# A change to a kernel

A Trainium2 kernel in Tile for eight cores. Each change is traced through the code before it is run; then its result is given, and at the end why.

## The inputs

From the reference program:

~~~python
D_MODEL = 1024
BATCH = 1
SEQ = 256
DEPTH = 1
HG_HEADS = 4
HG_DK = 128
HG_DV = 128
HG_W = HG_HEADS * HG_DV
HG_CHUNK = 64
HG_F_MIN = 1e-6
DA_HEADS = 4
DA_DQK = 64
DA_DV = 2 * DA_DQK
DA_W = DA_HEADS * DA_DV
DA_QBLOCK = 128
MASK_VALUE = -1e30
RW_HEADS = 8
RW_DH = 64
RW_W = RW_HEADS * RW_DH
RW_LORA_W = 64
RW_LORA_A = 64
RW_LORA_G = 128
RW_IN_SIZES = (RW_W, RW_W, RW_W, RW_LORA_W, RW_LORA_A, RW_LORA_G)
RW_IN_W = 1792
RW_GN_EPS = 64e-5
IN_SIZES = (HG_HEADS * HG_DK, HG_HEADS * HG_DK, HG_W, HG_W,
            DA_HEADS * 2 * DA_DQK, DA_HEADS * 2 * DA_DQK, DA_W, RW_IN_W)
IN_W = 5376
N_BRANCH = 3
MIX_W = HG_W + DA_W + RW_W
N_EXPERTS = 16
N_GROUPS = 4
EXPERTS_PER_GROUP = 4
TOP_K = 2
D_EXPERT = 512
ALPHA = (2.0 * DEPTH) ** 0.25
BETA = (8.0 * DEPTH) ** -0.25
LN_EPS = 1e-5
RMS_EPS = 1e-6
kernel_name = "hybrid_hgrn2_diffattn_rwkv7_groupmoe_deepnorm"
_drawn_inputs = setup_float32
def setup_float32(seed: int = 0) -> dict:
    key = jax.random.key(0)
    ks = iter(jax.random.split(key, 40))
    L, D = DEPTH, D_MODEL
    def nrm(shape, std):
        return std * jax.random.normal(next(ks), shape, jnp.float32)
    return {
        "x": nrm((BATCH, SEQ, D), 1.0),
        "c": nrm((BATCH, D), 1.0),
        "w_ada": nrm((L, D, 6 * D), 0.5 * D ** -0.5),
        "b_ada": nrm((L, 6 * D), 0.02),
        "w_in": nrm((L, D, IN_W), D ** -0.5),
        "hg_lb_logits": nrm((L, HG_HEADS * HG_DK), 1.0),
        "hg_norm_g": 1.0 + nrm((L, HG_DV), 0.02),
        "da_lambda": nrm((L, 4, DA_DQK), 0.1),
        "da_subln_g": 1.0 + nrm((L, DA_DV), 0.02),
        "rw_mu": jax.random.uniform(next(ks), (L, RW_IN_W), jnp.float32),
        "rw_w0": -1.0 + nrm((L, RW_W), 0.5),
        "rw_w_up": nrm((L, RW_LORA_W, RW_W), 0.1),
        "rw_a0": nrm((L, RW_W), 0.1),
        "rw_a_up": nrm((L, RW_LORA_A, RW_W), RW_LORA_A ** -0.5),
        "rw_g_up": nrm((L, RW_LORA_G, RW_W), RW_LORA_G ** -0.5),
        "rw_k_k": 0.85 + nrm((L, RW_W), 0.02),
        "rw_k_a": 1.0 + nrm((L, RW_W), 0.02),
        "rw_r_k": nrm((L, RW_HEADS, RW_DH), 0.1),
        "rw_gn_g": 1.0 + nrm((L, RW_W), 0.02),
        "rw_gn_b": nrm((L, RW_W), 0.02),
        "w_merge": nrm((L, N_BRANCH, D, D), D ** -0.5),
        "b_merge": nrm((L, N_BRANCH, D), 0.02),
        "w_branch": nrm((L, MIX_W, D), BETA * HG_W ** -0.5),
        "w_out": nrm((L, D, D), BETA * D ** -0.5),
        "ln_g": 1.0 + nrm((L, 2, D), 0.02),
        "ln_b": nrm((L, 2, D), 0.02),
        "w_router": nrm((D, N_EXPERTS), D ** -0.5),
        "router_bias": nrm((N_EXPERTS,), 0.01),
        "w_exp_gate": nrm((L, N_EXPERTS, D, D_EXPERT), D ** -0.5),
        "w_exp_up": nrm((L, N_EXPERTS, D, D_EXPERT), D ** -0.5),
        "w_exp_down": nrm((L, N_EXPERTS, D_EXPERT, D), BETA * D_EXPERT ** -0.5),
    }
def setup_float32(seed=0):
    import zlib
    import numpy as np
    out = dict(_drawn_inputs(seed))
    spreads = {}
    factors = {'hg_norm_g': 3.818,
     'da_lambda': 2.688,
     'da_subln_g': 3.991,
     'rw_k_k': 8.0,
     'rw_k_a': 3.735,
     'rw_gn_g': 8.0,
     'rw_gn_b': 8.0,
     'b_merge': 4.056}
    for name, (base, spread) in spreads.items():
        noise = np.random.default_rng([zlib.crc32(name.encode()), seed]).standard_normal(out[name].shape)
        drawn = base * np.exp(spread * noise) if base else spread * noise
        out[name] = __import__('jax').numpy.asarray(drawn.astype(out[name].dtype))
    for name, factor in factors.items():
        out[name] = (out[name] * factor).astype(out[name].dtype)
    return out
def setup_inputs():
    return {k: jnp.asarray(v).astype(jnp.bfloat16) for k, v in setup_float32(0).items()}
~~~

## The kernel

This version passes the check below. Parts that the changes do not touch are left out, as marked.

~~~python
import ml_dtypes
import numpy as np
import concourse.bass as bass
from concourse import mybir
BF = mybir.dt.bfloat16
F32 = mybir.dt.float32
F16 = mybir.dt.float16
ALU = mybir.AluOpType
ACTF = mybir.ActivationFunctionType
AX = mybir.AxisListType
GROUP = [list(range(8))]
ALPHA = 2.0 ** 0.25
KAPPA = float(np.exp(-0.5))
LEVELS = (64, 32, 16, 8, 4)
LN_EPS, RMS_EPS, GN_EPS, KK_EPS = 1e-5, 1e-6, 64e-5, 1e-12
NLF_MAX = float(-np.log(1e-6))
ECLIP = 1e15
ND = (6, 2)
FILL_ROUNDS = (1,)
def input_shard_spec():
    a8 = ("core_a", "core_b", "hbm")
    return {
# ... lines 23 to 68 left out
def kernel(tc, ins, outs):
    nc = tc.nc
    V, S, G, T, SP = nc.vector, nc.scalar, nc.gpsimd, nc.tensor, nc.sync
# ... lines 72 to 75 left out
    def after(i, j):
        tc.add_manual_dep(i.ins, j.ins.name, dep, reason="pace")
    with (
        tc.sbuf_pool(name="sb", bufs=1) as sb,
        tc.tile_pool(name="psum", bufs=4, space=bass.MemoryType.PSUM) as ps,
        nc.allow_low_precision("bf16 activations"),
        nc.allow_non_contiguous_dma("weight slices"),
    ):
# ... lines 84 to 87 left out
        def hold(shape, dt, name):
            keep[name] = sb.tile(shape, dt, name=name)
        def st(shape, dt, name, tag=None):
            if name in keep:
                return keep[name]
            return pools[-1].tile(shape, dt, name=name, tag=tag or name)
# ... lines 94 to 107 left out
        def slab(shape, name, tag):
            return sb.tile(shape, BF, name=name, tag=tag)
        hold([128, 128], BF, "ones_bf")
        hold([128, 128], F32, "ones_f")
        hold([128, 512], BF, "fill")
        hold([128, 3, 256], F32, "gate")
# ... lines 114 to 127 left out
        def pw(shape, dt, name):
            return ps.tile(shape, dt, name=name, tag="pw", bufs=4)
        def ph(shape, dt, name):
            return ps.tile(shape, dt, name=name, tag="ph", bufs=2)
        def pd(shape, dt, name):
            return ps.tile(shape, dt, name=name, tag="pd", bufs=2)
        def load_table(set_id):
            return S.add_instruction(mybir.InstLoadActFuncSet(act_func_set_id=set_id, name=nc.get_next_instruction_name(), engine=S.engine, ins=[], outs=[]))
# ... lines 136 to 169 left out
        G.dma_start(out=s2[11:12, 0:64], in_=ins["rw_r_k"][0, :, :])
        pid = SP.partition_id()
        off256 = SP.snap(pid * 256)
        off512 = SP.snap(pid * 512)
        off128 = SP.snap((pid // 2) * 128)
        off64 = SP.snap(pid * 64)
        wav = ins["w_ada"][0].rearrange("(k p) c -> p k c", p=128)
        SP.dma_start(out=wada1, in_=wav[:, :, bass.ds(off256, 256)])
        SP.dma_start(out=xt[:, 0, :], in_=ins["x"][0, 0:128, :])
        pv = V.partition_id()
        hv = V.snap((pv % 2) * 128)
        win = ins["w_in"]
        def wslice(dst, base, n, off):
            return SP.dma_start(out=dst, in_=win[0, :, bass.ds(off + base, n)].rearrange("(k p) c -> p k c", p=128))
        SP.dma_start(out=s2[3:5, :], in_=ins["rw_mu"][0, 1536:1792].rearrange("(a p) -> a p", p=128))
        SP.dma_start(out=s2[5:6, :].rearrange("o (a q) -> o a q", a=2), in_=ins["rw_mu"][0:1, 0:1024].rearrange("o (a q) -> o a q", a=2)[:, :, bass.ds(off64, 64)])
        SP.dma_start(out=s2[6:7, 0:64], in_=ins["rw_mu"][0:1, bass.ds(off64 + 1024, 64)])
        SP.dma_start(out=w_lo[:], in_=win[0, :, 5120:5376].rearrange("(k p) c -> p k c", p=128))
        SP.dma_start(out=wup[0:64, 0, :], in_=ins["rw_w_up"][0])
        SP.dma_start(out=wup[64:128, 1, :], in_=ins["rw_a_up"][0])
        SP.dma_start(out=gup[:], in_=ins["rw_g_up"][0])
        SP.dma_start(out=s3[0:16, :], in_=ins["ln_g"][0].rearrange("a (k p) -> (a k) p", p=128))
        SP.dma_start(out=s3[16:32, :], in_=ins["ln_b"][0].rearrange("a (k p) -> (a k) p", p=128))
        ident = ctab[:, 0:128]
        hgmask = ctab[:, 128:896].rearrange("p (l t) -> p l t", l=6)
        m2 = ctab[:, 896:1152].rearrange("p (a t) -> p a t", a=2)
        ml = ctab[:, 1152:1280]
        rst = ctab[:, 1280:1536]
        ones_bf = st([128, 128], BF, "ones_bf")
        V.memset(ones_bf[:], 1.0)
        fill = st([128, 512], BF, "fill")
        V.memset(fill[:], 1.0)
        def warm(n, gate_inst=None):
            d_ = pw([128, 512], F32, "fill_ps")
            for q in range(n):
                i_ = T.matmul(d_[:], ones_bf[:], fill[:], start=True, stop=True)
                if gate_inst is not None and q == 0:
                    after(i_, gate_inst)
        warm(4)
        ones_f = st([128, 128], F32, "ones_f")
        G.memset(ones_f[:], 1.0)
        ident_f = st([128, 128], F32, "ident_f")
        V.tensor_copy(ident_f[:], ident)
        ident_h = st([128, 128], F16, "ident_h")
        G.tensor_copy(ident_h[:], ident)
        c_ps = pd([128, 8], BF, "c_ps")
        T.transpose(c_ps[:], s0[:], ident[0:8, 0:8])
        warm(3)
        cb_ps = pd([128, 48], BF, "cb_ps")
        T.transpose(cb_ps[:], s1[:], ident[0:48, 0:48])
        cc_ = st([128, 8], F32, "cc_")
        V.tensor_copy(cc_[:], c_ps[:])
        cb = st([128, 48], F32, "cb")
        ce = st([128, 8], F32, "ce")
        act(ce[:], c_ps[:], ACTF.Exp, scale=-1.0)
        V.tensor_scalar(ce[:], ce[:], ECLIP, 1.0, ALU.min, ALU.add)
        V.reciprocal(ce[:], ce[:])
        V.tensor_tensor(ce[:], cc_[:], ce[:], ALU.mult)
        csil = st([128, 8, 2], BF, "csil")
        V.tensor_copy(csil[:, :, 0], ce[:])
        i_ = V.tensor_tensor(csil[:, :, 1], ce[:], csil[:, :, 0], ALU.subtract)
        after(V.tensor_copy(cb[:], cb_ps[:]), i_)
        mod = st([128, 48], F32, "mod")
        modp = st([128, 48], F32, "modp")
        modl_inst = []
        modl_mm = [None]
        pe_gate = []
        def pe_late(i, first):
            if first and pe_gate:
                after(i, pe_gate[-1])
            return i
        def modulation(w, nj, base, name):
            m_ps = (pw if nj > 2 else pd)([128, nj, 2], F32, name + "_ps")
            for j in range(nj):
                for k in range(8):
                    modl_mm[0] = pe_late(T.matmul(m_ps[:, j, :], w[:, k, 128 * j:128 * j + 128], csil[:, k, :], start=k == 0, stop=k == 7), j + k == 0)
            ml_ = st([128, nj], F32, name + "_l")
            modl_inst.append(V.tensor_reduce(ml_[:], m_ps[:], AX.X, ALU.add))
            mr_ = st([128, 8, nj], F32, name + "_r")
            with tc.collective(replica_groups=GROUP, shared_outs=[mr_[:]], sems=1) as cc:
                (rv,) = cc.sems
                inc = cc.remote_dma_broadcast_einops(mr_[:], ml_[:], remote_sem=rv, repeat="R p f -> S p R f")
                cc.wait_inc(rv, inc, acquire=[mr_[:]])
            sl = slice(base, base + 8 * nj)
            V.tensor_tensor(mod[:, sl], mr_[:].rearrange("p r j -> p (r j)"), cb[:, base:base + 8 * nj], ALU.add)
            modl_inst.append(V.tensor_scalar(modp[:, sl], mod[:, sl], 1.0, None, ALU.add))
        xT = st([128, 8, 256], BF, "xT")
        modulation(wada1, 2, 0, "mod1")
        for kk in range(2):
            xp = pd([128, 4, 256], BF, "xp")
            for b in range(4):
                k = 4 * kk + b
                for a in range(2):
                    T.transpose(xp[:, b, 128 * a:128 * a + 128], xt[:, a, 128 * k:128 * k + 128], ident)
            (V.tensor_copy if kk % 2 else S.copy)(xT[:, 4 * kk:4 * kk + 4, :], xp[:])
        gated = [
            SP.dma_start(out=w_rk[:, :, 0, :], in_=win[0, :, bass.ds(off64 + 3584, 64)].rearrange("(k p) c -> p k c", p=128)),
            SP.dma_start(out=w_rk[:, :, 1, :], in_=win[0, :, bass.ds(off64 + 4096, 64)].rearrange("(k p) c -> p k c", p=128)),
            wslice(w_v, 4608, 64, off64),
            SP.dma_start(out=ctab[:, 128:], in_=common[:, 128:]),
            wslice(w_f, 512, 128, off128),
            wslice(w_q, 0, 128, off128),
            wslice(w_oiv[:, :, 0:128], 1536, 128, off128),
            wslice(w_oiv[:, :, 128:256], 1024, 128, off128),
            wslice(w_oiv[:, :, 256:384], 3072, 128, off128),
            SP.dma_start(out=ktab[:], in_=percore[bass.ds(pid, 1)].rearrange("o p c -> (o p) c")),
            wslice(w_dq, 2048, 128, off128),
            wslice(w_dk, 2560, 128, off128),
        ]
        gng = st([128, 64], BF, "gng")
        gnb = st([128, 64], BF, "gnb")
        hng = st([128, 128], BF, "hng")
        dsg = st([128, 128], BF, "dsg")
        dlm = st([128, 256], BF, "dlm")
        gated.append(SP.dma_start(out=wada2, in_=wav[:, :, bass.ds(off512 + 2048, 512)]))
        gated.append(SP.dma_start(out=gng[:], in_=ins["rw_gn_g"][0:1, :].to_broadcast([128, 64])))
        gated.append(SP.dma_start(out=gnb[:], in_=ins["rw_gn_b"][0:1, :].to_broadcast([128, 64])))
        gated.append(SP.dma_start(out=hng[:], in_=ins["hg_norm_g"][0:1, :].to_broadcast([128, 128])))
        gated.append(SP.dma_start(out=dsg[:], in_=ins["da_subln_g"][0:1, :].to_broadcast([128, 128])))
        gated.append(SP.dma_start(out=dlm[:], in_=ins["da_lambda"].rearrange("o a d -> o (a d)").to_broadcast([128, 256])))
        for g_ in gated:
            after(g_, modl_inst[0])
        pc = st([128, 48], F32, "pc")
        npc = st([128, 48], F32, "npc")
        hpc = st([128, 48], F32, "hpc")
        omp = st([128, 48], F32, "omp")
        s2_ps = pd([128, 12], BF, "s2_ps")
        T.transpose(s2_ps[:], s2[:], ident[0:12, 0:12])
        V.tensor_copy(pc[:, 32:44], s2_ps[:])
        V.tensor_scalar(npc[:, 32:44], pc[:, 32:44], -1.0, None, ALU.mult)
        V.tensor_scalar(hpc[:, 32:44], pc[:, 32:44], 0.5, None, ALU.mult)
        V.tensor_scalar(omp[:, 32:44], pc[:, 32:44], -1.0, 1.0, ALU.mult, ALU.add)
        warm(6)
        uh = st([128, 8, 386], F16, "uh")
        G.memset(uh[:, :, 128:130], 0.0)
        for k in range(8):
            dst = uh[:, k, 130:386]
            if k in (1, 4):
                act(dst, xT[:, k, :], ACTF.Identity, scale=modp[:, 8 + k:9 + k], bias=mod[:, k:k + 1])
            else:
                (G if k in (3, 6) else V).tensor_scalar(dst, xT[:, k, :], modp[:, 8 + k:9 + k], mod[:, k:k + 1], ALU.mult, ALU.add)
        own_inst = V.tensor_copy(uh[:, :, 0:128], uh[:, :, bass.ds(hv + 130, 128)])
        wm = st([128, 3, 8, 128], BF, "wm", "wm")
        last_g = SP.dma_start(out=wm[:], in_=ins["w_merge"][0].rearrange("b (k p) c -> p (b k) c", p=128))
        after(last_g, modl_inst[0])
        wb = st([128, 8, 128], BF, "wb")
        wbr = st([64, 8, 128], BF, "wbr")
        after(SP.dma_start(out=wb[:], in_=ins["w_branch"][0, 0:1024, :].rearrange("(k p) c -> p k c", p=128)), modl_inst[0])
        rwb = ins["w_branch"][0, 1024:1536, :].rearrange("(k p) c -> p k c", p=64)
        after(SP.dma_start(out=wbr[:], in_=rwb), modl_inst[0])
        wo = st([128, 8, 1024], BF, "wo")
        after(SP.dma_start(out=wo[:], in_=ins["w_out"][0].rearrange("(k p) c -> p k c", p=128)), modl_inst[0])
        wr = st([128, 8, 16], BF, "wr")
        after(SP.dma_start(out=wr[:], in_=ins["w_router"].rearrange("(k p) e -> p k e", p=128)), modl_inst[0])
        lnb2 = st([32, 1024], BF, "lnb2")
        after(SP.dma_start(out=lnb2[:], in_=ins["ln_b"][0, 1:2, :].to_broadcast([32, 1024])), modl_inst[0])
        rbias = st([128, 16], BF, "rbias")
        after(SP.dma_start(out=rbias[:], in_=ins["router_bias"].rearrange("(o e) -> o e", o=1).to_broadcast([128, 16])), modl_inst[0])
        wg = [st([128, 8, 512], BF, "wg0")[:], None]
        wu = [st([128, 8, 512], BF, "wu0")[:], None]
        def load_w(dst, nm, e):
            return SP.dma_start(out=dst, in_=ins[nm][0, e].rearrange("(k p) c -> p k c", p=128))
        xTo = st([128, 8, 32], F32, "xTo")
        after(V.tensor_scalar(xTo[:], xT[:, :, bass.ds(pv * 32, 32)], ALPHA, None, ALU.mult), own_inst)
        def mm8(o_, ws_, cols):
            for k in range(8):
                last = pe_late(T.matmul(o_, ws_[k], uh[:, k, cols], start=k == 0, stop=k == 7), k == 0)
                mm_all.append(last)
            return last
        mm_all = []
        proj_last = []
        def proj2(o_, w):
            for cols, half_ in ((slice(0, 128), 0), (slice(130, 258), 1)):
                mm8(o_[:, 128 * half_:128 * half_ + 128], [w[:, k, :] for k in range(8)], cols)
        def proj(w, m, cols, name, out=None):
            p_ = pw([m, 257], F32, name) if out is None else out
            proj_last.append(mm8(p_[:] if out is None else p_, [w[:, k, :] for k in range(8)], cols))
            return p_
        allc = slice(130, 386)
        shc = slice(129, 386)
        def shift(p_, m, col, name, dst):
            tmp = st([m, 256], F32, name + "_tmp")
            act(tmp[:], p_[:, 1:257], ACTF.Copy, scale=omp[0:m, col:col + 1])
            for lo, hi, d in dst:
                V.scalar_tensor_tensor(d, p_[lo:hi, 0:256], pc[lo:hi, col:col + 1], tmp[lo:hi, :], ALU.mult, ALU.add)
        wa_ps = proj(w_lo[:, :, 0:128], 128, shc, "wa_ps")
        waT = st([128, 256], F32, "waT")
        shift(wa_ps, 128, 35, "wa", [(0, 128, waT[:])])
        rk_ps = proj(w_rk.rearrange("p k a q -> p k (a q)"), 128, shc, "rk_ps")
        after(mm_all[8], mm_all[7])
        rT = st([64, 256], F32, "rT")
        kT = st([64, 256], F32, "kT")
        shift(rk_ps, 128, 37, "rk", [(0, 64, rT[:]), (64, 128, kT[:])])
        kkr = st([64, 256], F32, "kkr")
        V.tensor_scalar(kkr[:], kT[:], pc[0:64, 41:42], None, ALU.mult)
        kks = st([64, 256], F32, "kks")
        kks_inst = act(kks[:], kkr[:], ACTF.Square)
        ss_ps = pw([64, 256], F32, "ss_ps")
        ss_inst = T.matmul(ss_ps[:], ones_f[0:64, 0:64], kks[:], start=True, stop=True)
        act(waT[0:64, :], waT[0:64, :], ACTF.Tanh)
        ya_ps = pw([64, 2, 256], F32, "ya_ps")
        wupf = st([128, 2, 64], F32, "wupf")
        G.tensor_copy(wupf[:], wup[:])
        gupf = st([128, 64], F32, "gupf")
        G.tensor_copy(gupf[:], gup[:])
        T.matmul(ya_ps[:, 0, :], wupf[:, 0, :], waT[:], start=True, stop=True)
        T.matmul(ya_ps[:, 1, :], wupf[:, 1, :], waT[:], start=True, stop=True)
        ya = st([64, 2, 256], F32, "ya")
        v_ps = proj(w_v, 64, shc, "v_ps")
        vT = st([64, 256], F32, "vT")
        shift(v_ps, 64, 38, "v", [(0, 64, vT[:])])
        gd_ps = proj(w_lo[:, :, 128:256], 128, shc, "gd_ps")
        gdT = st([128, 256], F32, "gdT")
        shift(gd_ps, 128, 36, "gd", [(0, 128, gdT[:])])
        act(ya[:, 0, :], ya_ps[:, 0, :], ACTF.Tanh, bias=hpc[0:64, 39:40], scale=0.5)
        ya_last = act(ya[:, 1, :], ya_ps[:, 1, :], ACTF.Tanh, bias=hpc[0:64, 40:41], scale=0.5)
        V.tensor_scalar(ya[:, 0, :], ya[:, 0, :], 0.5, 0.5, ALU.mult, ALU.add)
        sy, sa = ya[:, 0, :], ya[:, 1, :]
        cd = st([64, 256], F32, "cd")
        V.tensor_tensor_scan(cd[:], rst[0:64, :], sy, 0.0, ALU.mult, ALU.add)
        V.tensor_scalar(ya[:, 1, :], ya[:, 1, :], 0.5, 0.5, ALU.mult, ALU.add)
        dd = st([64, 2, 2, 128], F32, "dd")
        cd3 = cd[:].rearrange("p (c t) -> p c t", c=2)
        V.tensor_tensor(dd[:, 0], cd3, cd3[:, :, 63:64].to_broadcast([64, 2, 128]), ALU.subtract)
        V.tensor_tensor(dd[:, 1].rearrange("p c t -> p (c t)"), dd[:, 0].rearrange("p c t -> p (c t)"), sy, ALU.subtract)
        log_table = load_table(6)
        after(log_table, ya_last)
        after(log_table, kks_inst)
        en = st([64, 256], F32, "en")
        act(en[:], dd[:, 0].rearrange("p c t -> p (c t)"), ACTF.Exp, scale=KAPPA)
        ee = st([64, 2, 256], F32, "ee")
        act(ee[:, 1, :], dd[:, 1].rearrange("p c t -> p (c t)"), ACTF.Exp, scale=-KAPPA)
        ee_inst = act(ee[:, 0, :], dd[:, 0].rearrange("p c t -> p (c t)"), ACTF.Exp, scale=-KAPPA)
        pe_gate.append(ss_inst)
        rn = st([64, 256], F32, "rn")
        V.tensor_scalar(rn[:], ss_ps[:], KK_EPS, None, ALU.max)
        after(act(rn[:], rn[:], ACTF.Ln), log_table)
        rn_inst = act(rn[:], rn[:], ACTF.Exp, scale=-0.5)
        kk_ = st([64, 256], F32, "kk_")
        V.tensor_tensor(kk_[:], kkr[:], rn[:], ALU.mult)
        kka = st([64, 256], F32, "kka")
        V.tensor_tensor(kka[:], kk_[:], sa, ALU.mult)
        ka = st([64, 256], F32, "ka")
        G.tensor_scalar(ka[:], sa, pc[0:64, 42:43], omp[0:64, 42:43], ALU.mult, ALU.add)
        k2 = st([64, 256], F32, "k2")
        G.tensor_tensor(k2[:], kT[:], ka[:], ALU.mult)
        ar = st([64, 2, 2, 128], F32, "ar")
        bk = st([64, 2, 256], F32, "bk")
        V.scalar_tensor_tensor(bk[:, 0, :], kka[:], -1.0, en[:], ALU.mult, ALU.mult)
        V.tensor_tensor(ar[:, :, 0, :], kk_[:].rearrange("p (c t) -> p c t", c=2), ee[:, 1, :].rearrange("p (c t) -> p c t", c=2), ALU.mult)
        ar_inst = V.tensor_tensor(ar[:, :, 1, :], rT[:].rearrange("p (c t) -> p c t", c=2), ee[:, 0, :].rearrange("p (c t) -> p c t", c=2), ALU.mult)
        V.tensor_tensor(bk[:, 1, :], k2[:], en[:], ALU.mult)
        rkk = st([64, 256], F32, "rkk")
        G.tensor_tensor(rkk[:], rT[:], k2[:], ALU.mult)
        vtok = st([128, 4, 64], F32, "vtok")
        tv_ps = pd([128, 2, 64], F32, "tv_ps")
        for c in range(2):
            T.transpose(tv_ps[:, c, :], vT[:, 128 * c:128 * c + 128], ident_f[0:64, 0:64])
        after(S.copy(vtok[:, 0:2, :], tv_ps[:]), log_table)
        sgb = st([128, 256], F32, "sgb")
        after(act(sgb[:], gdT[:], ACTF.Exp, scale=-1.0), rn_inst)
        V.tensor_scalar(sgb[:], sgb[:], ECLIP, 1.0, ALU.min, ALU.add)
        act(sgb[:], sgb[:], ACTF.Ln)
        act(sgb[:], sgb[:], ACTF.Exp, scale=-1.0)
        ownf = slice(0, 256)
        own = slice(0, 128)
        z_ps = ph([128, 256], F32, "z_ps")
        proj2(z_ps, w_f)
        ze = st([128, 256], F32, "ze")
        after(act(ze[:], z_ps[:], ACTF.Exp, scale=-1.0), ee_inst)
        V.tensor_scalar(ze[:], ze[:], ECLIP, 1.0, ALU.min, ALU.add)
        act(ze[:], ze[:], ACTF.Ln)
        hk = st([128, 256], F32, "hk")
        act(hk[:], ze[:], ACTF.Exp, scale=-1.0)
        hkb = st([128, 256], F32, "hkb")
        V.tensor_scalar(hkb[:], hk[:], -1.0, 1.0, ALU.mult, ALU.add)
        V.tensor_scalar(ze[:], ze[:], NLF_MAX, None, ALU.min)
        hc = st([128, 256], F32, "hc")
        V.tensor_tensor_scan(hc[:], rst, ze[:], 0.0, ALU.mult, ALU.add)
        q_ps = proj(w_q, 128, own, "q_ps", out=ph([128, 128], F32, "q_ps")[:])
        qb = st([128, 128], F32, "qb")
        after(S.copy(qb[:], q_ps), ee_inst)
        gb_ps = pw([128, 2, 2, 128], F32, "gb_ps")
        n_ps = pw([128, 2, 128], F32, "n_ps")
        for c in range(2):
            cs = slice(128 * c, 128 * c + 128)
            gb_ = T.matmul(gb_ps[:, c, 0], bk[:, 0, cs], ar[:, c, 0, :], start=True, stop=True)
            n_inst = T.matmul(n_ps[:, c, :], ar[:, c, 0, :], bk[:, 0, cs], start=True, stop=True)
        tr_ps = pd([128, 2, 64], F32, "tr_ps")
        for c in range(2):
            T.transpose(tr_ps[:, c, :], bk[:, c, 0:128], ident_f[0:64, 0:64])
        S.copy(vtok[:, 2:4, :], tr_ps[:])
        gbm = st([128, 2, 128], BF, "gbm")
        grb = st([128, 2, 128], F32, "grb")
        gkm = st([128, 2, 2, 128], F32, "gkm")
        nm = st([128, 2, 128], BF, "nm")
        for c in range(2):
            V.tensor_tensor(gbm[:, c], gb_ps[:, c, 0], m2[:, 0], ALU.mult)
            V.tensor_tensor(nm[:, c, :], n_ps[:, c, :], ml, ALU.mult)
        mtw = [pw([128, 512], F32, "mt_ps%d" % c) for c in range(2)]
        mt_ps = [w_[:, 0:128] for w_ in mtw]
        mt = None
        pn = [nm[:, c, :] for c in range(2)]
        pnt = [gbm[:, c, :] for c in range(2)]
        for c in range(2):
            T.matmul(mt_ps[c], ident, ident, start=True, stop=False)
            T.matmul(mt_ps[c], ident, pnt[c], start=False, stop=True)
        mts = [None, None]
        sq_mark, sq_all = [], []
        for j in range(1, 7):
            for c in range(2):
                m_ = st([128, 128], BF, "mts%d_%d" % (c, j), "mts%d_%d" % (c, j % 2))
                (V.tensor_copy if c else S.copy)(m_[:], mt_ps[c])
                mts[c] = m_
                sq_ps = pw([128, 2, 128], F32, "sq_ps")
                sq_ = T.matmul(sq_ps[:, 0, :], pnt[c], pn[c], start=True, stop=True)
                sq_all.append(sq_)
                if j == 4:
                    sq_mark.append(sq_)
                if j < 6:
                    T.matmul(sq_ps[:, 1, :], pn[c], pnt[c], start=True, stop=True)
                q_ = st([128, 2, 128], BF, "pw%d_%d" % (c, j), "pw%d_%d" % (c, j % 2))
                nn = 2 if j < 6 else 1
                (S.copy if c else V.tensor_copy)(q_[:, 0:nn, :], sq_ps[:, 0:nn, :])
                pn[c], pnt[c] = q_[:, 0, :], q_[:, 1, :]
                neu = T.matmul(mt_ps[c], pn[c], m_[:], start=False, stop=True, skip_group_check=True)
                if c == 1 and j in FILL_ROUNDS:
                    after(T.matmul(mtw[1][:, 128:512], ones_bf[:], fill[:, 0:384], start=False, stop=True, skip_group_check=True), neu)
        iv_ps = ph([128, 384], F32, "iv_ps")
        for k in range(8):
            after(T.matmul(iv_ps[:], uh[:, k, 0:128], w_oiv[:, k, :], start=k == 0, stop=k == 7), sq_all[k])
        g_ps = pd([128, 2, 65], F32, "g_ps")
        for c in range(2):
            after(T.matmul(g_ps[:, c, 0:64], sgb[:, 128 * c:128 * c + 128], gupf[:], start=True, stop=True), sq_all[2 + c])
            T.matmul(g_ps[:, c, 64:65], rkk[:, 128 * c:128 * c + 128], pc[0:64, 43:44], start=True, stop=True)
        gg = st([128, 2, 65], F32, "gg")
        after(S.copy(gg[:], g_ps[:]), neu)
        mtf = []
        for c in range(2):
            m_ = st([128, 128], F32, "mtf%d" % c)
            (V.tensor_copy if c else S.copy)(m_[:], mt_ps[c])
            mtf.append(m_)
        gk_ps = pd([128, 2, 2, 128], F32, "gk_ps")
        for c in range(2):
            cs = slice(128 * c, 128 * c + 128)
            rhs = ar[:, c].rearrange("p a t -> p (a t)")
            gk_ = T.matmul(gk_ps[:, c].rearrange("p a t -> p (a t)"), bk[:, 1, cs], rhs, start=True, stop=True)
            after(gk_, sq_mark[c])
            T.matmul(gb_ps[:, c, 1], bk[:, 0, cs], ar[:, c, 1, :], start=True, stop=True, skip_group_check=True)
        for c in range(2):
            V.tensor_tensor(gkm[:, c], gk_ps[:, c], m2, ALU.mult)
            V.tensor_tensor(grb[:, c], gb_ps[:, c, 1], m2[:, 1], ALU.mult)
        gsc = st([128, 2, 64], F32, "gsc")
        gof = st([128, 2, 64], F32, "gof")
        after(V.tensor_tensor(gsc[:], gg[:, :, 0:64], gng[:].unsqueeze(1).to_broadcast([128, 2, 64]), ALU.mult), neu)
        for c in range(2):
            after(V.scalar_tensor_tensor(gof[:, c, :], vtok[:, c, :], gg[:, c, 64:65], gnb[:], ALU.mult, ALU.add), neu)
        V.tensor_tensor(gof[:], gof[:], gg[:, :, 0:64], ALU.mult)
        ivb = st([128, 2, 256], F16, "ivb")
        ogs = st([128, 128], F32, "ogs")
        after(S.copy(ivb[:, 0, :], iv_ps[:, 128:384]), neu)
        ogr = st([128, 128], F32, "ogr")
        after(S.copy(ogr[:], iv_ps[:, 0:128]), neu)
        oge = st([128, 128], F32, "oge")
        oge_inst = act(oge[:], ogr[:], ACTF.Exp, scale=-1.0)
        V.tensor_scalar(oge[:], oge[:], ECLIP, 1.0, ALU.min, ALU.add)
        act(oge[:], oge[:], ACTF.Ln)
        act(oge[:], oge[:], ACTF.Exp, scale=-1.0)
        pe_gate.append(n_inst)
        lm = st([128, 2, 64], F32, "lm")
        dl4 = dlm[:].rearrange("p (a b d) -> p a b d", a=2, b=2)
        after(G.tensor_tensor(lm[:], dl4[:, :, 0, :], dl4[:, :, 1, :], ALU.mult), neu)
        lr = st([128, 2], F32, "lr")
        lred_inst = V.tensor_reduce(lr[:], lm[:], AX.X, ALU.add)
        after(lred_inst, neu)
        lr_inst = act(lr[:], lr[:], ACTF.Exp)
        lam = st([128, 1], F32, "lam")
        V.tensor_tensor(lam[:], lr[:, 1:2], lr[:, 0:1], ALU.subtract)
        V.tensor_scalar(lam[:], lam[:], 0.8 - 0.6, None, ALU.subtract)
        dq_ps = proj(w_dq, 128, own, "dq_ps", out=pd([128, 128], F32, "dq_ps")[:])
        dqb = st([128, 2, 128], F32, "dqb")
        G.memset(dqb[:], 0.0)
        after(S.copy(dqb[0:64, 0, :], dq_ps[0:64, :]), ee_inst)
        i_ = V.tensor_copy(dqb[64:128, 1, :], dq_ps[64:128, :])
        after(i_, ar_inst)
        after(lred_inst, i_)
        dk_ps = pd([128, 256], F32, "dk_ps")
        proj2(dk_ps, w_dk)
        dkb = st([128, 256], F32, "dkb", "rk_tmp")
        dkb_inst = S.copy(dkb[:], dk_ps[:])
        after(dkb_inst, ee_inst)
        after(lr_inst, dkb_inst)
        after(oge_inst, dkb_inst)
        sc_ps = pd([128, 2, 256], F32, "sc_ps")
        iv2_ps = ph([128, 256], F32, "iv2_ps")
        for k in range(8):
            after(T.matmul(iv2_ps[:], uh[:, k, 130:258], w_oiv[:, k, 128:384], start=k == 0, stop=k == 7), sq_all[4 + k])
        after(S.copy(ivb[:, 1, :], iv2_ps[:]), neu)
        for m in range(2):
            T.matmul(sc_ps[:, m, :], ident, ktab[:, 0:256], start=True, stop=False)
            T.matmul(sc_ps[:, m, :], dqb[:, m, :], dkb[:], start=False, stop=True)
        mx = st([128, 2], F32, "mx")
        nmx = st([128, 2], F32, "nmx")
        pe_ = st([128, 2, 256], F32, "pe_")
        sm = st([128, 2], F32, "sm")
        V.tensor_reduce(mx[:], sc_ps[:], AX.X, ALU.max)
        V.tensor_scalar(nmx[:], mx[:], -0.125, None, ALU.mult)
        for m in range(2):
            act(pe_[:, m, :], sc_ps[:, m, :], ACTF.Exp, bias=nmx[:, m:m + 1], scale=0.125, accum_out=sm[:, m:m + 1])
        ratio = st([128, 1], F32, "ratio")
        V.reciprocal(ratio[:], sm[:, 1:2])
        V.scalar_tensor_tensor(ratio[:], ratio[:], sm[:, 0:1], lam[:], ALU.mult, ALU.mult)
        rs0 = st([128, 1], F32, "rs0")
        pb = st([128, 256], F16, "pb")
        pb_inst = V.scalar_tensor_tensor(pb[:], pe_[:, 1, :], ratio[:], pe_[:, 0, :], ALU.mult, ALU.add)
        after(V.reciprocal(rs0[:], sm[:, 0:1]), pb_inst)
        pT_ps = pd([128, 2, 128], F16, "pT_ps")
        for j in range(2):
            pT_inst = T.transpose(pT_ps[:, j, :], pb[:, 128 * j:128 * j + 128], ident_h[:])
        pTb = st([128, 2, 128], F16, "pTb")
        S.copy(pTb[:], pT_ps[:])
        do_ps = pd([128, 128], F32, "do_ps")
        for j in range(2):
            T.matmul(do_ps[:], pTb[:, j, :], ivb[:, j, 128:256], start=j == 0, stop=j == 1)
        dsq = st([128, 128], F32, "dsq")
        dss = st([128, 1], F32, "dss")
        act(dsq[:], do_ps[:], ACTF.Square, scale=rs0[:], accum_out=dss[:])
        act(dss[:], dss[:], ACTF.Ln, bias=eps[:, 2:3], scale=1.0 / 128 / (1.0 - (0.8 - 0.6)) ** 2)
        dss_inst = act(dss[:], dss[:], ACTF.Exp, scale=-0.5)
        V.tensor_tensor(dss[:], dss[:], rs0[:], ALU.mult)
        oda = st([128, 128], F32, "oda")
        V.scalar_tensor_tensor(oda[:], do_ps[:], dss[:], dsg[:], ALU.mult, ALU.mult)
        xws = pw([128, 5, 64], F32, "xws")
        x_ps, w_ps, s_ps = xws[:, 0:2, :], xws[:, 2:4, :], xws[0:64, 4, :]
        xs = st([128, 2, 64], F32, "xs")
        ws = st([128, 2, 64], F32, "ws")
        o_ps = pw([128, 2, 64], F32, "o_ps")
        T.matmul(x_ps[:, 0, :], gkm[:, 0, 0, :], vtok[:, 0, :], start=True, stop=True)
        S.copy(xs[:, 0, :], x_ps[:, 0, :])
        T.matmul(w_ps[:, 0, :], mtf[0][:], xs[:, 0, :], start=True, stop=True)
        V.tensor_copy(ws[:, 0, :], w_ps[:, 0, :])
        T.matmul(s_ps, vtok[:, 3, :], vtok[:, 0, :], start=True, stop=False)
        i_ = T.matmul(s_ps, vtok[:, 2, :], ws[:, 0, :], start=False, stop=True)
        T.matmul(o_ps[:, 0, :], gkm[:, 0, 1, :], vtok[:, 0, :], start=True, stop=False)
        o0_inst = T.matmul(o_ps[:, 0, :], grb[:, 0, :], ws[:, 0, :], start=False, stop=True)
        after(o0_inst, i_)
        sf = st([64, 1], F32, "sf")
        V.tensor_tensor(sf[:], dd[:, 0, 0, 127:128], cd[:, 191:192], ALU.add)
        act(sf[:], sf[:], ACTF.Exp, scale=-KAPPA)
        s1s = st([64, 64], F32, "s1s")
        V.tensor_scalar(s1s[:], s_ps, sf[:], None, ALU.mult)
        after(T.matmul(x_ps[:, 1, :], gkm[:, 1, 0, :], vtok[:, 1, :], start=True, stop=False), i_)
        x1_inst = T.matmul(x_ps[:, 1, :], ar[:, 1, 0, :], s1s[:], start=False, stop=True)
        after(x1_inst, o0_inst)
        o1_inst = T.matmul(o_ps[:, 1, :], gkm[:, 1, 1, :], vtok[:, 1, :], start=True, stop=False)
        after(o1_inst, x1_inst)
        o1_inst = T.matmul(o_ps[:, 1, :], ar[:, 1, 1, :], s1s[:], start=False, stop=False)
        V.tensor_copy(xs[:, 1, :], x_ps[:, 1, :])
        T.matmul(w_ps[:, 1, :], mtf[1][:], xs[:, 1, :], start=True, stop=True)
        ws1_inst = V.tensor_copy(ws[:, 1, :], w_ps[:, 1, :])
        after(ws1_inst, pb_inst)
        o1_last = T.matmul(o_ps[:, 1, :], grb[:, 1, :], ws[:, 1, :], start=False, stop=True)
        bst = st([128, 2, 6], F32, "bst")
        mv = st([128, 2, 2], F32, "mv")
        for c in range(2):
            V.bn_stats(bst[:, c, :], o_ps[:, c, :])
            V.bn_aggr(mv[:, c, :], bst[:, c, :])
        grs = st([128, 2], F32, "grs")
        act(grs[:], mv[:, :, 1], ACTF.Ln, bias=eps[:, 0:1])
        act(grs[:], grs[:], ACTF.Exp, scale=-0.5)
        on = st([128, 2, 64], F32, "on")
        orw = st([128, 2, 64], F32, "orw")
        for c in range(2):
            V.scalar_tensor_tensor(on[:, c, :], o_ps[:, c, :], mv[:, c, 0:1], gsc[:, c, :], ALU.subtract, ALU.mult)
        for c in range(2):
            V.scalar_tensor_tensor(orw[:, c, :], on[:, c, :], grs[:, c:c + 1], gof[:, c, :], ALU.mult, ALU.add)
        pe_gate.append(neu)
        gate = st([128, 3, 256], F32, "gate")
        gt = {}
        def merge_mm(b):
            gt[b] = (pd if b == 1 else pw)([128, 256], F32, "gt_ps")
            mm8(gt[b][:], [wm[:, b, k, :] for k in range(8)], allc)
        def merge_act(b, first):
            after(act(gate[:, b, :], gt[b][:], ACTF.Exp, bias=npc[:, 32 + b:33 + b], scale=-1.0), first)
            V.tensor_scalar(gate[:, b, :], gate[:, b, :], ECLIP, 1.0, ALU.min, ALU.add)
            after(act(gate[:, b, :], gate[:, b, :], ACTF.Ln), hss_inst)
            act(gate[:, b, :], gate[:, b, :], ACTF.Exp, scale=-1.0)
# ... lines 657 to 714 left out
        hss = st([128, 1], F32, "hss")
        act(hsq[:], ho_ps[:], ACTF.Square, accum_out=hss[:])
        act(hss[:], hss[:], ACTF.Ln, bias=eps[:, 1:2], scale=1.0 / 128)
        hss_inst = act(hss[:], hss[:], ACTF.Exp, scale=-0.5)
        ohg = st([128, 128], F32, "ohg")
# ... lines 720 to 727 left out
        oR = {nm: st([64, 8, 256] if nm == "oRW" else [128, 8, 128], F16, nm + "_r") for nm in ("oDA", "oHG", "oRW")}
        oT_ps = pw([64, 2, 128], F32, "oRW_ps")
        for c in range(2):
            T.transpose(oT_ps[:, c, :], orw[:, c, :], ident_f[:])
# ... lines 732 to 749 left out
            def send(nm, sem):
                return cc.remote_dma_broadcast_einops(oR[nm][:], oS[nm][:], remote_sem=sem, repeat="R p f -> S p R f")
# ... lines 752 to 757 left out
        br01 = [pd([128, 256], F32, "br0"), ph([128, 256], F32, "br1")]
        br2 = pw([128, 256], F32, "br2")
        def branch(b, nm):
            o4 = oR[nm][:].rearrange("p (h a) t -> p h a t", a=2)
            for h in range(4):
                i_ = T.matmul(br01[b][:], wb[:, 4 * b + h, :], o4[:, h], start=h == 0, stop=h == 3)
            return i_
# ... lines 765 to 767 left out
        br_last = branch(0, "oHG")
        warm(8, br_last)
        mg01 = st([128, 2, 256], F32, "mg01")
        mgf = st([128, 256], F32, "mgf")
# ... lines 772 to 778 left out
        with tc.collective(replica_groups=GROUP, shared_outs=[mgR[:]], sems=1) as cc:
            (rv,) = cc.sems
            inc = cc.remote_dma_broadcast_einops(mgR[:], mgs[:].rearrange("p (s j) -> p s j", j=32), remote_sem=rv, rearrange="R p S f -> S p R f")
            cc.wait_inc(rv, inc, acquire=[mgR[:]])
        mix = [pw([128, 4, 32], F32, "mix%d" % a) for a in range(2)]
        for d in range(8):
            for k in range(8):
                i_ = T.matmul(mix[d // 4][:, d % 4, :], wo[:, k, 128 * d:128 * d + 128], mgR[:, k, :], start=k == 0, stop=k == 7)
                if d + k == 0:
                    mix_first = i_
        warm(3, i_)
        after(load_w(wu[0], "w_exp_up", 0), mix_first)
        def bc(col, n=8):
            return col.unsqueeze(2).to_broadcast([128, n, 32])
        def bt(row, n=8):
            return row.unsqueeze(1).to_broadcast([128, n, 32])
# ... lines 795 to 800 left out
        mx_ = st([128, 8, 32], F32, "mx_")
        sp1 = pw([128, 2, 32], F32, "sp1")
        H = (slice(0, 4), slice(4, 8))
        for a in range(2):
            V.tensor_tensor(mx_[:, H[a]], mix[a][:], bc(modp[:, 16 + 4 * a:20 + 4 * a], 4), ALU.mult)
            V.tensor_tensor(r1[:, H[a]], mx_[:, H[a]], xTo[:, H[a]], ALU.add)
            act(rb1[:, 1, H[a]], r1[:, H[a]], ACTF.Square)
            V.tensor_copy(rb1[:, 0, H[a]], r1[:, H[a]])
            for d in range(4 * a, 4 * a + 4):
# ... lines 810 to 828 left out
        V.tensor_tensor(u2f[:], u2f[:], bc(ab[:, 1, :]), ALU.add)
        warm(9, m1_inst)
        uR = [st([128, 8, 4, 32], BF, "uR%d" % a) for a in range(2)]
        with tc.collective(replica_groups=GROUP, shared_outs=[uR[0][:], uR[1][:]], sems=2) as cc:
# ... lines 833 to 838 left out
        after(V.tensor_copy(wrf[:], wr[:]), mgs_inst)
        lg_ps = pw([32, 16], F32, "lg_ps")
        for k in range(8):
            lg_last = T.matmul(lg_ps[:], u2f[:, k, :], wrf[:, k, :], start=k == 0, stop=k == 7)
        warm(3, lg_last)
        after(load_w(wg[1], "w_exp_gate", 1), lg_last)
        lmx = st([32, 1], F32, "lmx")
# ... lines 846 to 848 left out
        psm = st([32, 1], F32, "psm")
        pexp = act(pr[:], lg_ps[:], ACTF.Exp, bias=lmx[:], accum_out=psm[:])
        silu_table = load_table(18)
        after(silu_table, pexp)
# ... lines 853 to 877 left out
        def gate_up(e, m):
            gp = pw([128, 256], F32, "gp")
            up = (ph if m % 2 else pd)([128, 256], F32, "up")
            for k in range(8):
# ... lines 882 to 890 left out
        def weigh(e, m):
            G.tensor_tensor(hT[:, e, m, :], sgs[e, m][:], cbr[:, e, :], ALU.mult)
        first, _ = gate_up(0, 0)
        after(load_w(wu[1], "w_exp_up", 1), first)
        gate_up(0, 1)
        ct_ps = pw([16, 32], F32, "ct_ps")
        ct_inst = T.transpose(ct_ps[:], pr[:], ident_f[0:32, 0:32])
        ctb = st([16, 32], BF, "ctb")
# ... lines 899 to 905 left out
        last3, _ = gate_up(0, 3)
        cb2_ps = pw([128, 2, 256], F32, "cb2_ps")
        for e in range(2):
            i_ = T.matmul(cb2_ps[:, e, :], ktab[0:16, 272 + 128 * e:400 + 128 * e], cR[:].rearrange("p r j -> p (r j)"), start=True, stop=True)
# ... lines 910 to 937 left out
        for d in range(8):
            yp = (pw if d % 2 else ph)([128, 256], F32, "yp")
            for e in range(2):
                for m in range(4):
# ... lines 942 to 952 left out
        with tc.collective(replica_groups=GROUP, shared_outs=[y_[:] for y_ in yR], sems=len(ND)) as cc:
# ... lines 954 to 956 left out
            for a in range(len(ND)):
                cc.wait_inc(cc.sems[a], incs[a], acquire=[yR[a][:]])
        warm(6)
        rb2 = st([128, 2, 8, 32], BF, "rb2")
        sp2 = pd([128, 32], F32, "sp2")
# ... lines 962 to 964 left out
        for a, n in enumerate(ND):
            lo = base[a]
            y_ps.append((pw, ph)[a]([128, n, 32], F32, "y_ps%d" % a))
            yv = y_ps[a][:].rearrange("p d j -> p (d j)")
            for l in range(2):
# ... lines 970 to 972 left out
            V.tensor_copy(rb2[:, 0, lo:lo + n, :], y_ps[a][:])
            act(rb2[:, 1, lo:lo + n, :], y_ps[a][:], ACTF.Square)
        for d in range(8):
            T.matmul(sp2[:], ones_bf[:], rb2[:, 0, d, :], start=d == 0, stop=d == 7)
# ... lines 977 to 995 left out
        for a in range(2):
            hs = slice(4 * a, 4 * a + 4)
            V.tensor_tensor(fob[:, hs, :], fo[:, hs, :], pc[:, 8 + 4 * a:12 + 4 * a].unsqueeze(2).to_broadcast([128, 4, 32]), ALU.mult)
            ft_ps = (pw, ph)[a]([32, 4, 128], BF, "ft_ps%d" % a)
            for k in range(4):
                T.transpose(ft_ps[:, k, :], fob[:, 4 * a + k, :], ident)
# ... lines 1002 to 1013 left out
~~~

## The check

Each version is built for the chip and then run in the instruction-level simulator with its race detector on. The run must end, and the outputs must be finite and agree with the reference within bounds. A version can fail by a data race, a semaphore race, a deadlock, NaN or inf, wrong values, a read of memory that it has not written, or a refusal by the build. The simulator fills memory that was never written with NaN and refuses most reads of bytes that still belong to an earlier tile. Tile gives a tile its slot at its first write; tiles of one tag take their slots in the order in which the code first writes them, while other ready work may be reordered; a deadlock over slots is found when the kernel is built.

## Change 1, to the kernel above

~~~diff
--- before.py
+++ after.py
@@ -373,7 +373,8 @@
         gupf = st([128, 64], F32, "gupf")
         G.tensor_copy(gupf[:], gup[:])
         T.matmul(ya_ps[:, 0, :], wupf[:, 0, :], waT[:], start=True, stop=True)
-        T.matmul(ya_ps[:, 1, :], wupf[:, 1, :], waT[:], start=True, stop=True)
+        ya_mm = T.matmul(ya_ps[:, 1, :], wupf[:, 1, :], waT[:], start=True, stop=True)
+        after(ss_inst, ya_mm)
         ya = st([64, 2, 256], F32, "ya")
         v_ps = proj(w_v, 64, shc, "v_ps")
         vT = st([64, 256], F32, "vT")
@@ -395,6 +396,7 @@
         log_table = load_table(6)
         after(log_table, ya_last)
         after(log_table, kks_inst)
+        after(kks_inst, ya_last)
         en = st([64, 256], F32, "en")
         act(en[:], dd[:, 0].rearrange("p c t -> p (c t)"), ACTF.Exp, scale=KAPPA)
         ee = st([64, 2, 256], F32, "ee")
@@ -449,6 +451,7 @@
         q_ps = proj(w_q, 128, own, "q_ps", out=ph([128, 128], F32, "q_ps")[:])
         qb = st([128, 128], F32, "qb")
         after(S.copy(qb[:], q_ps), ee_inst)
+        warm(4, ss_inst)
         gb_ps = pw([128, 2, 2, 128], F32, "gb_ps")
         n_ps = pw([128, 2, 128], F32, "n_ps")
         for c in range(2):
~~~

### Trace

1. The hunks, in order.
 - Hunk 1 names the second ya matmul `ya_mm` and adds `after(ss_inst, ya_mm)`. It touches `ss_ps` and `ya_ps`, both PSUM tag "pw" with 4 bufs.
 - Hunk 2 adds `after(kks_inst, ya_last)`, an edge between two ScalarE activations: the Square that writes `kks` and the second Tanh into `ya`.
 - Hunk 3 adds `warm(4, ss_inst)`, a new `fill_ps` tile [128, 512] F32 (2 KiB, one bank) of tag "pw", before `gb_ps`.

2. Direction of an edge. `after(i, j)` calls `tc.add_manual_dep(i.ins, j.ins.name, ...)`. The use `after(i_, gate_inst)` inside `warm` gates the filler, so `i` waits for `j`. Hunk 1 therefore makes `ss_inst` wait for `ya_mm`, and hunk 2 makes `kks_inst` wait for `ya_last`.

3. An edge to an instruction traced later is not a fault by itself. `after(lred_inst, i_)` and `after(lr_inst, dkb_inst)` have that shape. There the waiting instruction writes `lr`, whose tag is its own, and nothing that produces `dqb` or `dkb` reads `lr`. The question for each new edge is whether its target depends, by data or by slot order, on the instruction that waits.

4. Data dependencies of hunk 1. `ya_mm` reads `wupf[:, 1, :]` and `waT`. `wupf` comes from `G.tensor_copy(wupf[:], wup[:])`; `waT` comes from `shift(wa_ps, ...)` and the in-place Tanh on rows 0:64. None of them reads `ss_ps` or `kks`. By data alone there is no cycle.

5. Data dependencies of hunk 2. `ya_last` reads `ya_ps[:, 1, :]` and `hpc[0:64, 40:41]`, and writes `ya[:, 1, :]`. `kks_inst` reads `kkr`, and only `ss_inst` reads `kks`. By data alone the chain is `ya_mm`, `ya_last`, `kks_inst`, `ss_inst`, then `rn`, with no loop. `log_table` waits for both activations, which remains consistent: neither waits for `log_table`. In-order ScalarE can be scheduled as Tanh first, Square next, table load last.

6. Slot order of tag "pw". The first writes in the code around this place are:
 - `wa_ps` by its projection;
 - `rk_ps` by its projection;
 - `ss_ps` by `ss_inst = T.matmul(ss_ps[:], ...)`;
 - `ya_ps` by `T.matmul(ya_ps[:, 0, :], ...)`;
 - then `v_ps` and `gd_ps`.
 Tiles of one tag are first written in the order in which the code writes them. `ss_inst` is the only write of `ss_ps`, and so its first one. Hence the first ya matmul, which claims the slot of `ya_ps`, cannot precede `ss_inst`.

7. Does `ya_mm` escape that order, being the second write of its tile? It writes `ya_ps[:, 1, :]` of the same tile, which has no slot until its first write. That first write, in code order, is the half-0 matmul. If half 1 were reordered ahead, it would itself be the first write of `ya_ps` and stand behind `ss_ps` all the same. Either way `ya_mm` needs `ss_inst` placed first.

8. The loop closes: `ss_inst` waits for `ya_mm` by hunk 1, `ya_mm` waits for the slot of `ya_ps`, and that slot comes only after `ss_ps` has been first written by `ss_inst`. Four buffers do not help, since the order of first writes is what blocks, not a lack of free slots.

9. Hunk 2 closes a second loop independently: `ss_inst` reads `kks`; `kks_inst` waits for `ya_last`; `ya_last` reads `ya_ps`; `ya_ps` stands behind `ss_ps`. Removing either edge alone would leave the other cycle.

10. Hunk 3. The filler matmuls read `ones_bf` and `fill`, both memset in full near the top, with legal bf16 operands and a 512-column output in one bank. Each has `start=True, stop=True`, and no one reads the result. Its tag position is after `gd_ps` and before `gb_ps`, and its gate `ss_inst` stands earlier in the tag. This edge points backwards and adds no cycle. The slot is released after the fourth matmul. No SBUF grows.

11. Races and values. The new edges only add order. No read moves before its writer, and `kks`, `ss_ps` and `rn` keep their producers. Nothing here fails ahead of the slot cycle.

12. Weighing. The cycle over first-write order in tag "pw" is independent of timing and is met when the kernel is built, before any simulated instruction. The forecast is a deadlock: `ss_inst` and the ya matmuls wait on each other.

Verdict before the run: it deadlocks (chance of passing: 8 in 100).

### Result

The version deadlocked.

~~~text
concourse.bass_interp.DeadlockException: Deadlock detected!
Core 0, ins I-346, InstActivation from kernel.py::366 deadlocked waiting for instruction I-385, InstActivation from kernel.py::386 to complete in instruction I-346
Core 0, ins I-348, InstMatmult from kernel.py::368 deadlocked waiting for instruction I-346, InstActivation from kernel.py::366 to complete in instruction I-348
Core 0, ins I-348, InstMatmult from kernel.py::368 deadlocked waiting for instruction I-356, InstMatmult from kernel.py::376 to start in instruction I-348
Core 0, ins I-355, InstMatmult from kernel.py::375 deadlocked waiting for instruction I-348, InstMatmult from kernel.py::368 to start in instruction I-355
Core 0, ins I-356, InstMatmult from kernel.py::376 deadlocked waiting for instruction I-355, InstMatmult from kernel.py::375 to start in instruction I-356
Core 0, ins I-356, InstMatmult from kernel.py::376 deadlocked waiting for instruction I-348, InstMatmult from kernel.py::368 to start in instruction I-356
Core 0, ins I-359, InstMatmult from kernel.py::336 deadlocked waiting for instruction I-355, InstMatmult from kernel.py::375 to start in instruction I-359
Core 0, ins I-360, InstMatmult from kernel.py::336 deadlocked waiting for instruction I-355, InstMatmult from kernel.py::375 to start in instruction I-360
Core 0, ins I-360, InstMatmult from kernel.py::336 deadlocked waiting for instruction I-359, InstMatmult from kernel.py::336 to start in instruction I-360
Core 0, ins I-361, InstMatmult from kernel.py::336 deadlocked waiting for instruction I-355, InstMatmult from concourse/ker
~~~

## Trying a fix

Steps 8 and 9 found both loops. Line 368, `ss_inst` (I-348), waits for `ya_mm` (I-356, line 376) and `kks_inst` (I-346, line 366), which waits for `ya_last` (I-385, line 386). I-355, line 375, waits for I-348 to start. The message is cut.

~~~diff
--- before.py
+++ after.py
@@ -364,7 +364,4 @@
         V.tensor_scalar(kkr[:], kT[:], pc[0:64, 41:42], None, ALU.mult)
         kks = st([64, 256], F32, "kks")
-        kks_inst = act(kks[:], kkr[:], ACTF.Square)
-        ss_ps = pw([64, 256], F32, "ss_ps")
-        ss_inst = T.matmul(ss_ps[:], ones_f[0:64, 0:64], kks[:], start=True, stop=True)
         act(waT[0:64, :], waT[0:64, :], ACTF.Tanh)
         ya_ps = pw([64, 2, 256], F32, "ya_ps")
@@ -375,5 +372,4 @@
         T.matmul(ya_ps[:, 0, :], wupf[:, 0, :], waT[:], start=True, stop=True)
         ya_mm = T.matmul(ya_ps[:, 1, :], wupf[:, 1, :], waT[:], start=True, stop=True)
-        after(ss_inst, ya_mm)
         ya = st([64, 2, 256], F32, "ya")
         v_ps = proj(w_v, 64, shc, "v_ps")
@@ -385,4 +381,8 @@
         act(ya[:, 0, :], ya_ps[:, 0, :], ACTF.Tanh, bias=hpc[0:64, 39:40], scale=0.5)
         ya_last = act(ya[:, 1, :], ya_ps[:, 1, :], ACTF.Tanh, bias=hpc[0:64, 40:41], scale=0.5)
+        kks_inst = act(kks[:], kkr[:], ACTF.Square)
+        ss_ps = pw([64, 256], F32, "ss_ps")
+        ss_inst = T.matmul(ss_ps[:], ones_f[0:64, 0:64], kks[:], start=True, stop=True)
+        after(ss_inst, ya_mm)
         V.tensor_scalar(ya[:, 0, :], ya[:, 0, :], 0.5, 0.5, ALU.mult, ALU.add)
         sy, sa = ya[:, 0, :], ya[:, 1, :]
~~~

The first writes of tag "pw" now run `wa_ps`, `rk_ps`, `ya_ps`, `v_ps`, `gd_ps`, `ss_ps`, so nothing that `ya_mm` or `ya_last` needs stands behind `ss_inst`, and all edges of the change point backwards. With 4 bufs, `gd_ps` and `ss_ps` need earlier slots, released by the shifts or by `ya_last`. The filler still follows `ss_inst`. The left-out lines and the changed schedule keep a small risk, but the operands and values are the same. Chance of passing: 90 in 100.

The patched version passed the check.

The pass confirms that both new edges and `warm(4, ss_inst)` can stand together once `ss_ps` is written later; no run tested one hunk alone, and the patched version was not run on a chip. The patch cures the fault and keeps the whole change. It gives up some freedom: `ss_inst` now also stands behind the first writes of `v_ps` and `gd_ps`, which neither edge asked for. By the same rule, writing `ss_ps` between `ya_ps` and `v_ps` would also break both loops without those two orders; that was not run.

## Why change 1 failed

The rule that decides the case is stated with the check: tiles of one tag are first written in the order in which the code writes them. Both new edges made `ss_inst`, the first writer of `ss_ps`, wait for work that needs `ya_ps`, a later tile of tag "pw". The kernel before the change had the same tile order but neither edge, so `ss_inst` could go first.

On a chip. The build stops while the instructions are being ordered, so no program exists and nothing reaches a chip.

The trace in hindsight. Steps 6 to 8 decided the first loop, and the message also prints the direct wait of the second ya matmul on `ss_inst` that step 7 argued for. Step 9's second loop is borne out by the wait of the Square for the second Tanh, together with the printed waits of `ss_inst` for the Square and of both ya matmuls for `ss_inst`; the Tanh's own wait for `ya_ps` is read from the code, since the message is cut. Its claim that either edge alone suffices follows from the tag order but was not run. The patched version keeps both edges and passes, which bears out steps 4 and 5: by data alone there is no cycle. It also contains `warm(4, ss_inst)` untouched, in agreement with step 10.

To carry over. When a manual edge makes the first writer of a tile, or an instruction that this writer needs, wait for a later instruction, follow that later instruction back through the tiles it reads and writes and through its own waits. If it needs a tile of the same tag that is first written after the waiting tile in code order, the edge closes a cycle however many buffers the tag has.
